# A change to a kernel

A Trainium2 kernel in Tile. Each change is traced through the code before it is run; then its result is given, and at the end why.

## The inputs

From the reference program:

~~~python
D_MODEL = 1024
BATCH = 1
SEQ = 1024
DEPTH = 1
N_MEM = 256
ATTN_HEADS = 8
ATTN_HEAD_DIM = D_MODEL // 16
DILATED_PATTERNS = ((128, 1), (512, 4), (2048, 16))
RET_HEADS = 4
RET_QK_DIM = D_MODEL // 16
RET_V_DIM = D_MODEL // 8
RET_CHUNK = 128
RET_BASE_EXP = 5
ATTN_WIDTH = ATTN_HEADS * ATTN_HEAD_DIM
RET_QK_WIDTH = RET_HEADS * RET_QK_DIM
RET_V_WIDTH = RET_HEADS * RET_V_DIM
MIX_WIDTH = ATTN_WIDTH + RET_V_WIDTH
IN_PROJ_COLS = 3 * ATTN_WIDTH + 2 * RET_QK_WIDTH + 2 * RET_V_WIDTH
MEM_HEADS = 4
MEM_HEAD_DIM = D_MODEL // MEM_HEADS
N_GROUPS = 4
EXPERTS_PER_GROUP = 8
N_EXPERTS = N_GROUPS * EXPERTS_PER_GROUP
EXPERT_TOP_K = 2
EXPERT_FF = D_MODEL // 2
MOE_BLOCK = 128
NORM_EPS = 1e-6
GN_EPS = 1e-5
NEG_INF = -1e30
kernel_name = 'hybrid_dilated_retention_hmoe_encoder'
~~~

The reference program's inputs, by name, type and shape:

~~~text
x: float32 [1, 1024, 1024]
mem: float32 [1, 256, 1024]
norm_mix_w: float32 [1, 1024]
w_in: float32 [1, 1024, 3072]
attn_q_norm_w: float32 [1, 64]
attn_k_norm_w: float32 [1, 64]
ret_decay_f: float32 [1, 4]
ret_decay_b: float32 [1, 4]
ret_gn_w: float32 [1, 512]
w_out: float32 [1, 1024, 1024]
norm_mem_w: float32 [1, 1024]
norm_memkv_w: float32 [1, 1024]
w_mq: float32 [1, 1024, 1024]
w_mkv: float32 [1, 1024, 2048]
mem_q_norm_w: float32 [1, 256]
mem_k_norm_w: float32 [1, 256]
w_mo: float32 [1, 1024, 1024]
norm_moe_w: float32 [1, 1024]
w_group: float32 [1, 1024, 4]
w_router: float32 [1, 4, 1024, 8]
w_exp_gate: float32 [1, 32, 1024, 512]
w_exp_up: float32 [1, 32, 1024, 512]
w_exp_down: float32 [1, 32, 512, 1024]
~~~

## The kernel

This version passes the check below. Parts that the changes do not touch are left out, as marked.

~~~python
import math
from contextlib import ExitStack
import concourse.bass as bass
import concourse.tile as tile
from concourse import mybir
from concourse.bass import ds
from concourse.masks import make_identity
from concourse._compat import with_exitstack
F32 = mybir.dt.float32
F32R = mybir.dt.float32r
BF16 = mybir.dt.bfloat16
I32 = mybir.dt.int32
AF = mybir.ActivationFunctionType
OP = mybir.AluOpType
AX = mybir.AxisListType.X
PSUM = bass.MemoryType.PSUM
DRAM = bass.MemoryType.DRAM
P = 128
S = 1024
D = 1024
NT = S // P
KD = D // P
NMEM = 256
NEXP = 32
# ... lines 25 to 31 left out
PADJ = 16
# ... lines 33 to 60 left out
):
# ... lines 62 to 64 left out
        if dbg is not None and name in dbg:
            nc.sync.dma_start(dbg[name], ap)
    consts = ctx.enter_context(tc.tile_pool(name="consts", bufs=1, reuse_waits="tile"))
    cur = {}
    def sm():
        return cur["small"]
# ... lines 71 to 75 left out
    def bank(tag, bufs, name):
        return cur["psum"].tile([P, 512], F32, tag=tag, bufs=bufs, name=name)
# ... lines 78 to 87 left out
        act.activation(hi, src, AF.Identity, scale=scale)
        dve.scalar_tensor_tensor(lo, src, scale, hi.bitcast(F32), op0=OP.mult, op1=OP.subtract)
    def mm3(ps, ah, al, bh, bl, first, last, **kw):
        pe.matmul(ps, ah, bh, start=first, stop=False, **kw)
        pe.matmul(ps, al, bh, start=False, stop=False, **kw)
        pe.matmul(ps, ah, bl, start=False, stop=last, **kw)
# ... lines 94 to 113 left out
        def __init__(self, src, pool_, name, scale=None):
# ... lines 115 to 156 left out
    lg = consts.tile([P, 8], F32, name="lg")
    with ExitStack() as c1:
# ... lines 159 to 161 left out
        st = c1.enter_context(tc.tile_pool(name="p1st", bufs=2, reuse_waits="tile"))
        cx = c1.enter_context(ExitStack())
        sx = cx.enter_context(tc.tile_pool(name="p1x", bufs=2, side="right", reuse_waits="tile"))
        hTh = big.tile([P, KD, S], F32R, name="hTh")
        hTl = big.tile([P, KD, S], F32R, name="hTl")
        def load_x(u):
            xt = sx.tile([P, D], F32, tag="xt", bufs=3, name=f"xt{u}")
            nc.sync.dma_start(xt, x[u * P:(u + 1) * P, :])
            return xt
        def norm_a(u):
            xt = xts.pop(u) if u in xts else load_x(u)
# ... lines 173 to 175 left out
            rs = sm().tile([P, 1], F32, tag="rs", name=f"rs{u}")
            rsqrt(rs, ss, 1, 1.0 / D, NORM_EPS, "n1")
            xn = sx.tile([P, D], F32, tag="xn", name=f"xn{u}")
            dve.tensor_scalar(xn, xt, rs, None, op0=OP.mult)
            xts["n", u] = xn
        def norm_t(u):
            xn = xts.pop(("n", u))
# ... lines 183 to 188 left out
        def proj(ps, u, w):
            us = slice(u * P, (u + 1) * P)
# ... lines 191 to 208 left out
        Wkv.scale = col_weight(memkvw, KD, "kvw_t")
# ... lines 210 to 212 left out
        def unit_qk(c, u):
# ... lines 214 to 216 left out
            def chain():
# ... lines 218 to 221 left out
                rs = sm().tile([P, 8], F32, tag="rsq", name=f"rsq{c}_{u}")
# ... lines 223 to 225 left out
            def tail():
                pt = bank("tr", 3, f"tq{c}_{u}")
# ... lines 228 to 231 left out
                us = slice(u * P, u * P + P)
# ... lines 233 to 246 left out
        def unit_rqk(c, j):
# ... lines 248 to 269 left out
            def tail():
                if not isk:
                    return
                pt = bank("tr", 3, f"tkd{f}{half}")
# ... lines 274 to 333 left out
        def attn_consts():
            tmpA, tmpF, tmpK = [st.tile([P, 512], F32, tag="po", bufs=3, name=n)[:, 0:384] for n in ("tmpA", "tmpF", "tmpK")]
            tmpI, four = tmpF.bitcast(I32), tmpK.bitcast(I32)
            for r in range(4):
                pool.iota(tmpI[32 * r:32 * r + 32, :256].rearrange("p (k r x) -> p k r x", k=2, r=4),
                          pattern=[[128, 2], [1, 4], [4, 32]], base=-64 - r, channel_multiplier=-4)
# ... lines 340 to 371 left out
        def decay_tables():
# ... lines 373 to 376 left out
            pool.iota(iti.rearrange("p (k r x) -> p k r x", k=2, r=4), pattern=[[128, 2], [1, 4], [4, 32]], base=0,
                      channel_multiplier=0)
# ... lines 379 to 442 left out
    def load_head(hd, pl, pair):
# ... lines 444 to 452 left out
        for i in range(2):
            nc.sync.dma_start(H.kd[i].bitcast(F32), kd_s[i][:, hc].rearrange("(t p) c -> p t c", p=P))
            for r in range(4):
                base = rv_s[i][256 * r:256 * r + 32, hc]
# ... lines 457 to 465 left out
        H.kv, H.W, H.py, H.sq = [None] * 4, {}, {}, {}
# ... lines 467 to 473 left out
    with ExitStack() as c2:
# ... lines 475 to 512 left out
        def v_loads_A(hp):
            for i in range(2):
                for r in range(4):
                    base = v_s[i][r, 0:32, 192 * hp:192 * hp + 192]
                    src = bass.AP(tensor=base.tensor, offset=base.offset, ap=[[768, 32], [32 * 768, 9], [1, 192]])
                    nc.sync.dma_start(vA[i][32 * r:32 * r + 32].bitcast(F32), src)
        def v_loads_B(hp):
            for i in range(2):
                for r in range(4):
                    base = v_s[i][r, PADJ:PADJ + P, 192 * hp:192 * hp + 192]
# ... lines 523 to 619 left out
        def factors_1(pr):
# ... lines 621 to 630 left out
            dve.tensor_tensor(pr.ee, n[:, None, :].to_broadcast([P, 2, 16]), pr.nn, OP.subtract)
        def factors_2(pr):
            act.activation(pr.ee, pr.ee, AF.Exp)
        def factors_3(pr):
# ... lines 635 to 640 left out
            dve.tensor_tensor(t, ee, d[:, None, :].to_broadcast([P, 2, 16]), OP.mult)
# ... lines 642 to 644 left out
        def factors_5(pr):
            pr.fT = bank("x", 1, f"rt{pr.hp}")
# ... lines 647 to 650 left out
        def scale(pr, kind, b):
            hp, t = pr.hp, pr.o["t" + kind]
            tv = t.rearrange("p (t r y) -> p t r y", t=NT, r=4) if kind == "A" else t.rearrange("p (r t y) -> p t r y", t=NT, r=4)
            ps = bank("x", 1, f"R{kind}{hp}{b}")
# ... lines 655 to 658 left out
        def finish(pr):
            hp, tA, tB = pr.hp, pr.o["tA"], pr.o["tB"]
            pool.tensor_tensor(tB.rearrange("p (r t y) -> p r t y", r=4, t=NT),
                               tA.rearrange("p (t r y) -> p r t y", r=4, t=NT),
                               tB.rearrange("p (r t y) -> p r t y", r=4, t=NT), OP.add)
# ... lines 664 to 670 left out
        at = {10: [lambda: Hs.append(load_head(0, r0, wraw_pair))]}
        def plan(n, f):
            at.setdefault(n, []).append(f)
        for hp in range(4):
# ... lines 675 to 687 left out
            for i, (kind, b) in enumerate((("A", 0), ("A", 1), ("B", 0), ("B", 1))):
                plan(n + 25 + i, lambda hp=hp, kind=kind, b=b: scale(pairs[hp], kind, b))
# ... lines 690 to 718 left out
    with ExitStack() as c3:
        open_psum(c3, "ps3")
        rc = c3.enter_context(tc.tile_pool(name="rcon", bufs=1, reuse_waits="tile"))
# ... lines 722 to 724 left out
        ones1 = rc.tile([P, 1], F32, name="ones1")
        dve.memset(ones1, 1.0)
        it = rc.tile([P, 2, 256], I32, name="it")
        dpos = rc.tile([P, 2, 256], F32, name="dpos")
        dneg = rc.tile([P, 2, 256], F32, name="dneg")
        for r in range(4):
            for ps_ in range(2):
                pool.iota(it[32 * r:32 * r + 32, ps_].rearrange("p (k r x) -> p k r x", k=2, r=4),
                          pattern=[[128, 2], [1, 4], [4, 32]], base=-128 * ps_ - r, channel_multiplier=-4)
# ... lines 734 to 736 left out
        g256 = rc.tile([P, 4], F32, name="g256")
        for f in range(2):
            rows = slice(64 * f, 64 * f + 64)
            act.activation(g256[rows], lg[rows, 4 * f:4 * f + 4], AF.Exp, scale=256.0)
        F_, B_ = slice(0, 64), slice(64, 128)
        def decay_of(H):
            dve.tensor_scalar(H.Dt, dpos, lg[:, H.hd:H.hd + 1], None, op0=OP.mult)
            dve.scalar_tensor_tensor(H.Dt, dneg, lg[:, 4 + H.hd:5 + H.hd], H.Dt, op0=OP.mult, op1=OP.add)
            act.activation(H.Dt, H.Dt, AF.Exp)
        def chunk_sum(H, c):
            ps = bank("tr", 2, f"kv{H.hd}{c}")
# ... lines 748 to 769 left out
        def ret_scores(H, c):
            hd = H.hd
            cc = slice(256 * c, 256 * c + 256)
            ps = bank("sc", 2, f"rs{hd}{c}")
            for par in range(2):
                kc = slice(256 * c + P * par, 256 * c + P * par + P)
                for j in range(2):
                    pe.matmul(ps[:, 256 * par:256 * par + 256], H.KS[:, kc], H.QQ[j][:, cc], start=j == 0, stop=j == 1)
# ... lines 778 to 782 left out
        def ret_low(H, c):
            w, wh = H.W[c]
            wl = rw.tile([P, 512], F32R, tag="wl", bufs=3, name=f"wl{H.hd}{c}")
            dve.tensor_tensor(wl, w, wh.bitcast(F32), OP.subtract)
            H.W[c] = wh, wl
        def ret_out(H, c):
            hd = H.hd
            hf, ci = divmod(c, 2)
            if ci == 0:
                H.py[hf] = bank("o", 3, f"py{hd}{hf}")
            if c == 0:
                H.yo = rw.tile([P, S], F32, tag="yo", name=f"yo_{hd}")
            cc = slice(256 * c, 256 * c + 256)
            (Sh, Sl), (wh, wl), v, qd = H.S[c], H.W.pop(c), H.v, H.qd
            dst = H.py[hf][:, 256 * ci:256 * ci + 256]
            ops = [(Sh, qd[0][:, cc]), (Sl, qd[0][:, cc]), (Sh, qd[1][:, cc])]
            for par in range(2):
                t = 2 * c + par
                pc = slice(256 * par, 256 * par + 256)
# ... lines 802 to 805 left out
        def ret_gate(H, hf):
# ... lines 807 to 809 left out
            hs = slice(512 * hf, 512 * hf + 512)
            dve.scalar_tensor_tensor(H.yo[:, hs], H.py[hf], gn[:, hd:hd + 1], H.gt[:, hs], op0=OP.mult, op1=OP.mult)
        def ret_var(H, hf):
            if hf == 0:
                H.pv = bank("va", 1, f"pv{H.hd}")
# ... lines 815 to 817 left out
        def ret_rstd(H):
            H.rs = sm().tile([P, NT], F32, tag="grs", name=f"grs{H.hd}")
            rsqrt(H.rs, H.pv[:, 0:NT], NT, 1.0 / P, GN_EPS, "gn")
        def ret_rows(H):
            ps = bank("tr", 2, f"grt{H.hd}")
            pe.transpose(ps[0:NT, 0:P], H.rs, ident)
            H.rT = sm().tile([NT, P], F32, tag="rT", name=f"grT{H.hd}")
            dve.tensor_copy(H.rT, ps[0:NT, 0:P])
        def ret_norm(H):
            hd = H.hd
            ro = rw.tile([P, S], F32, tag="ro", bufs=1, name=f"ro{hd}")
            rov = ro.rearrange("p (r t y) -> p t r y", t=NT, r=4)
            for hf in range(2):
                psR = bank("sc", 2, f"gR{hd}{hf}")
                for i in range(4):
                    c = 4 * hf + i
                    pe.matmul(psR[:, i * P:i * P + P], ident[0:NT, c:c + 1].to_broadcast([NT, P]), H.rT,
# ... lines 835 to 897 left out
    with ExitStack() as c4:
# ... lines 899 to 901 left out
        st = c4.enter_context(tc.tile_pool(name="p4st", bufs=3, reuse_waits="tile"))
        mixh = big.tile([P, KD, S], F32R, name="mixh")
        mixl = big.tile([P, KD, S], F32R, name="mixl")
        Wo.pool = whl
        for k in range(KD):
# ... lines 907 to 912 left out
        for s_ in range(16):
            c, u = divmod(s_, 8)
            us, ccol = slice(u * P, u * P + P), slice(512 * c, 512 * c + 512)
            xt = st.tile([P, 512], F32, tag="xr", name=f"xr{c}_{u}")
            nc.sync.dma_start(xt, x[us, ccol])
            ps = bank("mm", 4, f"po{c}_{u}")
            for k in range(KD):
                wh, wl = Wo.w[c][k]
                mm3(ps, mixh[:, k, us], mixl[:, k, us], wh, wl, k == 0, k == KD - 1)
# ... lines 922 to 925 left out
            dve.tensor_tensor(xt, ps, xt, OP.add)
            nc.sync.dma_start(x1_s[us, ccol], xt)
# ... lines 928 to 930 left out
    prob_s = scratch.tile([S, D], F32, name="prob_s")
    h3_s = scratch.tile([S, D], F32, name="h3_s")
    list_s = scratch.tile([NEXP * CAP, 2], F32, name="list_s")
    xlist_s = scratch.tile([NX * P, 2], F32, name="xlist_s")
    mp = ctx.enter_context(tc.tile_pool(name="moeper", bufs=1, reuse_waits="tile"))
    lists = mp.tile([P, NEXP, 2], F32, name="lists")
    idx = mp.tile([P, NEXP], I32, name="idx")
    masks = mp.tile([P, NT, 2, NEXP], F32, name="masks")
    ranks = mp.tile([P, NT, NEXP], F32, name="ranks")
    ents = mp.tile([P, NT, 2, 2], F32, name="ents")
# ... lines 941 to 944 left out
    with ExitStack() as c5:
        cv = c5.enter_context(ExitStack())
        ck = c5.enter_context(ExitStack())
        vper = cv.enter_context(tc.tile_pool(name="p5v", bufs=1, side="right", reuse_waits="tile"))
        kper = ck.enter_context(tc.tile_pool(name="p5k", bufs=1, side="right", reuse_waits="tile"))
        kT = [kper.tile([P, 8, NMEM], F32R, name=f"kT{i}") for i in range(2)]
        vT = [vper.tile([P, 8, NMEM], F32R, name=f"vT{i}") for i in range(2)]
        def row_norm(st, xt, xn, name):
            ss = sm().tile([P, 1], F32, tag="ss", name=name + "ss")
            act.activation(xn, xt, AF.Square, accum_out=ss)
            rs = sm().tile([P, 1], F32, tag="rs", name=name + "rs")
            rsqrt(rs, ss, 1, 1.0 / D, NORM_EPS, "n1")
            return rs
        def norm_rows(st, xt, name):
            xn = st.tile([P, D], F32, tag="xn", bufs=2, name=name + "xn")
# ... lines 960 to 969 stand in the diff
            return res
        def split_T(hi, lo, banks):
            for kk, ps in enumerate(banks):
                split(hi[:, 4 * kk:4 * kk + 4], lo[:, 4 * kk:4 * kk + 4], ps.rearrange("p (k t) -> p k t", k=4))
        def head_norm(st, ps, name):
            psv = ps.rearrange("p (h d) -> p h d", h=2)
            sq = st.tile([P, 512], F32, tag="sq", bufs=1, name=name + "sq")
            act.activation(sq, ps, AF.Square)
            ss = sm().tile([P, 2], F32, tag="ssm", name=name + "ss")
            dve.tensor_reduce(ss, sq.rearrange("p (h d) -> p h d", h=2), axis=AX, op=OP.add)
            rs = sm().tile([P, 2], F32, tag="rsm", name=name + "rs")
            rsqrt(rs, ss, 2, 1.0 / 256, NORM_EPS, "nm")
            kn = st.tile([P, 512], F32, tag="kn", bufs=2, name=name + "kn")
            dve.tensor_tensor(kn.rearrange("p (h d) -> p h d", h=2), psv, rs[:, :, None].to_broadcast([P, 2, 256]),
                              OP.mult)
            return kn
        def four_T(kn, name):
            pt = bank("tr", 3, name)
            for i in range(4):
                pe.transpose(pt[:, i * P:i * P + P], kn[:, i * P:i * P + P], ident)
            return pt
        with ExitStack() as c7:
            open_psum(c7, "ps7")
            wqp = c7.enter_context(tc.tile_pool(name="p7w", bufs=8, reuse_waits="tile"))
            mw_t = col_weight(memw, KD, "mw_t")
            Wq = Weights(w_mq, wqp, "wq", mw_t)
            with ExitStack() as c6:
                big = c6.enter_context(tc.tile_pool(name="p6big", bufs=1, reuse_waits="tile"))
                whl = c6.enter_context(tc.tile_pool(name="p6whl", bufs=4, reuse_waits="tile"))
                st = c6.enter_context(tc.tile_pool(name="p6st", bufs=2, reuse_waits="tile"))
# ... lines 1000 to 1003 left out
                memh = big.tile([P, KD, NMEM], F32R, name="memh")
                meml = big.tile([P, KD, NMEM], F32R, name="meml")
                xns = []
                for m in range(2):
                    xt = st.tile([P, D], F32, tag="xt", name=f"mt{m}")
                    nc.sync.dma_start(xt, mem[m * P:m * P + P, :])
                    xns.append(norm_rows(st, xt, f"mem{m}"))
                for i in range(2):
                    Wkv.split(0, i)
                for m in range(2):
                    ms = slice(m * P, m * P + P)
                    split_T(memh[:, :, ms], meml[:, :, ms], rows_T(xns[m], f"mem{m}"))
                for i in range(2, 4):
                    Wkv.split(0, i)
                def unit_key(c, m):
                    ms = slice(m * P, m * P + P)
                    ps = bank("mm", 3, f"mk{c}{m}")
                    kn = []
                    def main():
                        for k in range(KD):
                            wh, wl = Wkv.w[c][k]
                            mm3(ps, memh[:, k, ms], meml[:, k, ms], wh, wl, k == 0, k == KD - 1)
# ... lines 1026 to 1033 left out
                def unit_value(c, f2):
                    ps = bank("mm", 3, f"mv{c}{f2}")
                    def main():
                        for fi in range(2):
                            f = 2 * f2 + fi
                            fs = slice(f * P, f * P + P)
                            for k in range(KD):
                                wh, wl = Wkv.w[c][k]
                                mm3(ps[:, 256 * fi:256 * fi + 256], wh[:, fs], wl[:, fs], memh[:, k], meml[:, k],
                                    k == 0, k == KD - 1)
                    def chain():
                        f0 = 4 * (c - 2) + 2 * f2
# ... lines 1046 to 1066 left out
            st = c7.enter_context(tc.tile_pool(name="p7st", bufs=2, reuse_waits="tile"))
            Wm = Weights(w_mo, None, "wm")
            X, HH, QQ_, QP, SP_, PR, KN = {}, {}, {}, {}, {}, {}, {}
            def x1_load(u):
                X[u] = st.tile([P, D], F32, tag="xt", name=f"x1t{u}")
                nc.sync.dma_start(X[u], x1_s[u * P:u * P + P, :])
            def q_feat(u, banks):
                HH[u] = [st.tile([P, KD, P], F32R, tag=f"hh{i}", name=f"hh{i}_{u}") for i in range(2)]
                split_T(HH[u][0], HH[u][1], banks)
            def q_proj(u, c):
                ps = QP[u, c] = bank("mm", 3, f"mq{u}{c}")
                for k in range(KD):
                    wh, wl = Wq.w[c][k]
                    mm3(ps, HH[u][0][:, k], HH[u][1][:, k], wh, wl, k == 0, k == KD - 1)
            def q_norm(u, c):
                KN[u, c] = head_norm(st, QP.pop((u, c)), f"mq{u}{c}")
            def q_T(u, c):
                return four_T(KN.pop((u, c)), f"mqt{u}{c}")
            def q_split(u, c, pt):
                QQ_[u, c] = [st.tile([P, 4, P], F32R, tag=f"qT{i}", name=f"qT{i}_{u}{c}") for i in range(2)]
                split(QQ_[u, c][0], QQ_[u, c][1], pt.rearrange("p (f t) -> p f t", f=4))
            def m_scores(u, c):
                sp = SP_[u, c] = bank("sc", 2, f"ms{u}{c}")
                qh, ql = QQ_.pop((u, c))
# ... lines 1091 to 1095 left out
            def m_softmax(u, c):
                sp = SP_.pop((u, c))
                if c == 0:
                    PR[u] = st.tile([P, 4, NMEM], F32, tag="prob", name=f"prob{u}")
                prob = PR[u]
                mx = sm().tile([P, 2], F32, tag="mmx", name=f"mmx{u}{c}")
                dve.tensor_reduce(mx, sp.rearrange("p (h m) -> p h m", h=2), axis=AX, op=OP.max)
                dve.tensor_scalar(mx, mx, -1.0, None, op0=OP.mult)
                den = sm().tile([P, 2], F32, tag="mden", name=f"mden{u}{c}")
                for h in range(2):
                    act.activation(prob[:, 2 * c + h], sp[:, 256 * h:256 * h + 256], AF.Exp, bias=mx[:, h:h + 1],
                                   accum_out=den[:, h:h + 1])
                dve.reciprocal(den, den)
                dve.tensor_tensor(prob[:, 2 * c:2 * c + 2], prob[:, 2 * c:2 * c + 2],
                                  den[:, :, None].to_broadcast([P, 2, NMEM]), OP.mult)
                if c == 1:
                    nc.sync.dma_start(prob_s[u * P:u * P + P, :], PR.pop(u).rearrange("p h m -> p (h m)"))
            x1_load(0)
            x1_load(1)
            XN = {0: norm_rows(st, X.pop(0), "c0")}
            q_feat(0, rows_T(XN.pop(0), "c0"))
            XN[1] = norm_rows(st, X.pop(1), "c1")
            for u in range(NT + 1):
                if u < NT - 2:
                    x1_load(u + 2)
                tb = rows_T(XN.pop(u + 1), f"c{u + 1}") if u + 1 < NT else None
                if u < NT:
# ... lines 1123 to 1125 left out
                if tb:
                    q_feat(u + 1, tb)
                if u > 0:
                    m_scores(u - 1, 0)
                    pt = q_T(u - 1, 1)
                if u < NT:
                    q_proj(u, 1)
                if u > 0:
                    q_split(u - 1, 1, pt)
                if u < NT:
# ... lines 1136 to 1138 left out
                if u + 2 < NT:
                    XN[u + 2] = norm_rows(st, X.pop(u + 2), f"c{u + 2}")
                if u > 0:
                    m_scores(u - 1, 1)
                if u < NT:
# ... lines 1144 to 1169 left out
                nc.sync.dma_start(dst, src)
        raws = Raws()
        with ExitStack() as c8:
            open_psum(c8, "ps8")
            vwp = c8.enter_context(tc.tile_pool(name="p8vw", bufs=1, reuse_waits="tile"))
            VW = [vwp.tile([P, 8, D], F32R, name=f"VW{i}") for i in range(2)]
            rc = c8.enter_context(tc.tile_pool(name="p8con", bufs=1, reuse_waits="tile"))
            with ExitStack() as c9:
                Wm.pool = c9.enter_context(tc.tile_pool(name="p9whl", bufs=4, reuse_waits="tile"))
                moew_b = rc.tile([P, D], F32, name="moew_b")
                nc.sync.dma_start(moew_b, bass.AP(tensor=moew.tensor, offset=moew.offset, ap=[[0, P], [1, D]]))
                wr = rc.tile([P, KD, 36], F32, name="wr")
                nc.sync.dma_start(wr, w_route.rearrange("(k p) c -> p k c", p=P))
                moew_t = rc.tile([P, KD], F32, name="moew_t")
# ... lines 1184 to 1190 stand in the diff
                onesb = rc.tile([P, P], BF16, name="onesb")
                tl = rc.tile([P, 1], I32, name="tl")
# ... lines 1193 to 1200 stand in the diff
                dve.tensor_copy(tokp, ii[:, 0:NT])
                pool.iota(tl, pattern=[[0, 1]], base=S, channel_multiplier=1)
                dve.tensor_copy(lists[:, :, 0], tl.to_broadcast([P, NEXP]))
                dve.tensor_copy(xlast, tl)
                dve.memset(lists[:, :, 1], 0.0)
                nc.sync.dma_start(list_s.rearrange("(e s) c -> s e c", s=CAP), lists[0:CAP])
                macc = rc.tile([P, NEXP], BF16, name="macc")
                dve.memset(macc, 0.0)
                for c in range(2):
                    cc = slice(512 * c, 512 * c + 512)
                    for h in range(4):
                        if c == 0:
# ... lines 1213 to 1219 stand in the diff
                                mm3(ps, vT[0][:, f, ms], vT[1][:, f, ms], wh, wl, dk == 0, dk == 1)
                            split(VW[0][:, 2 * h + m, cc], VW[1][:, 2 * h + m, cc], ps)
                        if c == 0:
                            Wm.split(1, h)
            cv.close()
            raws.pools[1] = ce.enter_context(tc.tile_pool(name="ew1", bufs=EW1, side="right", reuse_waits="tile")), "ew", EW1
            st = c8.enter_context(tc.tile_pool(name="p8st", bufs=2, reuse_waits="tile"))
            XR, PT, HB, LG, RT, RS = {}, {}, {}, {}, {}, {}
            def p_load(u):
                us = slice(u * P, u * P + P)
                XR[u] = st.tile([P, D], F32, tag="xt", bufs=3, name=f"x1b{u}")
                nc.sync.dma_start(XR[u], x1_s[us, :])
                PR[u] = st.tile([P, D], F32, tag="pr", name=f"prb{u}")
                nc.sync.dma_start(PR[u], prob_s[us, :])
            def p_split(u, banks):
                PT[u] = [st.tile([P, 8, P], F32R, tag=f"pT{i}", name=f"pT{i}_{u}") for i in range(2)]
# ... lines 1236 to 1254 stand in the diff
            def logits(u):
                pl_ = LG[u] = bank("lg", 2, f"lg{u}")
# ... lines 1257 to 1292 stand in the diff
                                      ohg[:, :, None].to_broadcast([P, 4, 8]), oh[:, None, :].to_broadcast([P, 4, 8]),
# ... lines 1294 to 1310 stand in the diff
                dve.tensor_tensor(dst, pr[:, 0:NEXP], dst, OP.add)
                md = sm().tile([P, 2, NEXP], F32, tag="md", name=f"md{u}")
                dve.tensor_tensor(md, masks[:, u], dst[:, None, :].to_broadcast([P, 2, NEXP]), OP.mult)
                di = sm().tile([P, 2], I32, tag="di", name=f"di{u}")
# ... lines 1315 to 1355 stand in the diff
            pe.matmul(pc[:, 0:NEXP], onesb, macc, start=True, stop=True)
            nbi = sm().tile([P, NEXP], I32, tag="nbi", name="nbi")
            dve.tensor_scalar(nblk, pc[:, 0:NEXP], float(-CAP), 0.0, op0=OP.add, op1=OP.max)
            dve.tensor_scalar(nblk, nblk, float(P - 1), None, op0=OP.add)
            dve.tensor_copy(nbi, nblk)
            dve.tensor_scalar(nbi, nbi, 7, None, op0=OP.logical_shift_right)
            dve.tensor_copy(nblk, nbi)
            nxf = sm().tile([P, 1], F32, tag="nxf", name="nxf")
            dve.tensor_reduce(nxf, nblk, axis=AX, op=OP.add)
            dve.tensor_copy(nxi, nxf)
    if dbg is not None and dbg.get("stop") == "2":
        nc.sync.dma_start(dbg["x2"], out)
        nc.sync.dma_start(dbg["h3"], h3_s)
        nc.sync.dma_start(dbg["lists"], lists[0:CAP])
        return
    with ExitStack() as c10:
# ... lines 1372 to 1374 left out
        st = c10.enter_context(tc.tile_pool(name="est", bufs=2, reuse_waits="tile"))
        class Block:
# ... lines 1377 to 1386 left out
            def gather(self):
                pool.indirect_dma_start(out=self.xg[0:self.ns], out_offset=None, in_=h3_s,
                                        in_offset=bass.IndirectOffsetOnAxis(ap=self.ix, axis=0),
                                        bounds_check=S - 1, oob_is_err=False)
            def x_T(self):
                self.xb = []
                ns = self.ns
                for kk in range(2):
                    pt = bank("tr", 2, f"xt{self.n}{kk}")
                    for i in range(4):
                        pe.transpose(pt[:, i * ns:i * ns + ns], self.xg[0:ns, (4 * kk + i) * P:(4 * kk + i + 1) * P],
                                     ident[0:ns, 0:ns])
                    self.xb.append(pt)
            def x_split(self):
                ns = self.ns
                self.x = [st.tile([P, KD, P], F32R, tag=f"x{i}", name=f"x{i}_{self.n}") for i in range(2)]
                for kk in range(2):
                    split(self.x[0][:, 4 * kk:4 * kk + 4, 0:ns], self.x[1][:, 4 * kk:4 * kk + 4, 0:ns],
                          self.xb[kk][:, 0:4 * ns].rearrange("p (f t) -> p f t", f=4))
            def gate_up(self, pre):
                ns = self.ns
                self.ps = [bank("gu", 4, f"p{i}{self.n}") for i in range(2)]
                for i in range(8):
                    if i >= pre:
                        self.split(i)
                    h, l = self.pairs.pop(i)
                    t = i // 2
                    for j in range(2):
                        k = 4 * (t // 2) + 2 * (i % 2) + j
                        mm3(self.ps[t % 2][0:ns], self.x[0][:, k, 0:ns], self.x[1][:, k, 0:ns], h[:, j], l[:, j],
                            k == 0, k == KD - 1)
# ... lines 1418 to 1423 left out
            def h_T(self):
                ns = self.ns
                self.hb = bank("tr", 2, f"ht{self.n}")
# ... lines 1427 to 1433 left out
            def down(self):
                ns = self.ns
                self.py = [bank("y", 2, f"py{self.n}{c}") for c in range(2)]
                for k in range(4):
                    self.split(8 + k)
                    h, l = self.pairs.pop(8 + k)
# ... lines 1440 to 1442 left out
            def put(self):
                ns = self.ns
                yo = st.tile([P, D], F32, tag="yo", name=f"yo{self.n}")
                for c in range(2):
                    act.activation(yo[0:ns, 512 * c:512 * c + 512], self.py[c][0:ns], AF.Identity, scale=self.gate)
                pool.indirect_dma_start(out=out, out_offset=bass.IndirectOffsetOnAxis(ap=self.ix, axis=0),
                                        in_=yo[0:ns], in_offset=None, bounds_check=S - 1, oob_is_err=False,
                                        compute_op=OP.add)
        xgs = [st.tile([P, D], F32, tag=f"xg{i}", bufs=1, name=f"xg{i}") for i in range(2)]
# ... lines 1452 to 1485 left out
        def expert_x(wg, wu, wd, ix, gate):
# ... lines 1487 to 1493 left out
            xg = xc.tile([P, D], F32, tag="xgx", name="xgx")
# ... lines 1495 to 1505 left out
        xc = c10.enter_context(tc.tile_pool(name="xcon", bufs=1, reuse_waits="tile"))
        nx = nc.values_load(nxi[0:1, 0:1], min_val=0, max_val=NX)
        with tc.If(nx > 0):
# ... lines 1509 to 1516 left out
            dve.tensor_tensor(xrow, a, nblk, OP.subtract)
# ... lines 1518 to 1520 left out
            pool.iota(bi, pattern=[[1, NX]], base=0, channel_multiplier=0)
            dve.tensor_copy(bf, bi)
            cmpb = xc.tile([P, NX, NEXP], F32, name="cmpb")
            dve.tensor_tensor(cmpb, a[:, None, :].to_broadcast([P, NX, NEXP]),
                              bf[:, :, None].to_broadcast([P, NX, NEXP]), OP.is_le)
            dve.tensor_reduce(bf, cmpb, axis=AX, op=OP.add)
# ... lines 1527 to 1529 left out
            dve.tensor_copy(xl_[:, :, 0], xlast.to_broadcast([P, NX]))
            dve.memset(xl_[:, :, 1], 0.0)
            nc.sync.dma_start(xlist_s.rearrange("(e s) c -> s e c", s=P), xl_)
            for u in range(NT):
                dst = xc.tile([P, NEXP], F32, tag="xdst", name=f"xdst{u}")
                dve.tensor_scalar(dst, ranks[:, u], float(CAP), 65536.0, op0=OP.is_lt, op1=OP.mult)
                dve.tensor_tensor(dst, dst, ranks[:, u], OP.add)
                dve.tensor_tensor(dst, dst, xrow, OP.add)
                md = xc.tile([P, 2, NEXP], F32, tag="xmd", name=f"xmd{u}")
                dve.tensor_tensor(md, masks[:, u], dst[:, None, :].to_broadcast([P, 2, NEXP]), OP.mult)
                df = xc.tile([P, 2], F32, tag="xdf", name=f"xdf{u}")
                di = xc.tile([P, 2], I32, tag="xdi", name=f"xdi{u}")
                dve.tensor_reduce(df, md, axis=AX, op=OP.add)
                dve.tensor_copy(di, df)
                for j in range(2):
                    pool.indirect_dma_start(out=xlist_s,
                                            out_offset=bass.IndirectOffsetOnAxis(ap=di[:, j:j + 1], axis=0),
                                            in_=ents[:, u, j], in_offset=None, bounds_check=NX * P - 1,
                                            oob_is_err=False)
            with tc.For_i(0, nx, 1) as b:
                eid = nc.values_load(bi[0:1, ds(b, 1)], engines=[mybir.EngineType.SP], min_val=0, max_val=NEXP - 1)
                ent = xc.tile([P, 2], F32, tag="xent", name="xent")
                nc.sync.dma_start(ent, xlist_s[ds(b * P, P), :])
                xi = xc.tile([P, 1], I32, tag="xi", name="xi")
                dve.tensor_copy(xi, ent[:, 0:1])
                expert_x(w_gate[ds(eid, 1)].rearrange("o d f -> (o d) f"),
                       w_up[ds(eid, 1)].rearrange("o d f -> (o d) f"),
                       w_down[ds(eid, 1)].rearrange("o d f -> (o d) f"), xi, ent[:, 1:2])
_OUT_ROWS = S
def kernel(**inputs):
# ... lines 1560 to 1567 left out
    layout = {
        "x": a["x"][0].reshape(S // 4, 4, D).transpose(1, 0, 2).reshape(S, D),
        "mem": a["mem"][0],
        "mixw": cols(a["norm_mix_w"][0], KD),
# ... lines 1572 to 1577 left out
        "memw": cols(a["norm_mem_w"][0], KD),
        "memkvw": cols(a["norm_memkv_w"][0], KD),
# ... lines 1580 to 1585 left out
        "w_route": np.concatenate([a["w_router"][0].transpose(1, 0, 2).reshape(D, NEXP), a["w_group"][0]], axis=1),
# ... lines 1587 to 1596 left out
    args.append(nc.dram_tensor("out_0_dram", (_OUT_ROWS, D), _mybir.dt.float32, kind="ExternalOutput").ap())
# ... lines 1598 to 1601 left out
    return np.ascontiguousarray(y.reshape(4, S // 4, D).transpose(1, 0, 2)).reshape(1, S, D)
~~~

## The check

Each version is built for the chip and then run in the instruction-level simulator with its race detector on. The run must end, and the outputs must be finite and agree with the reference within bounds. A version can fail by a data race, a semaphore race, a deadlock, NaN or inf, wrong values, a read of memory that it has not written, or a refusal by the build. The simulator fills memory that was never written with NaN and refuses most reads of bytes that still belong to an earlier tile. Tile gives a tile its slot at its first write; tiles of one tag take their slots in the order in which the code first writes them, while other ready work may be reordered; a deadlock over slots is found when the kernel is built. The race detector takes semaphore waits and drains, with what follows from them, as order. Queue order serves between TensorE's matmuls and transposes, except in the row-tile case below; on another engine it does not order a compute instruction's write after an earlier compute instruction's read, whatever the distance. It also counts as data races, when nothing orders them, two engines on one PSUM bank and 32-partition quadrant, reads included; two matmuls from different row tiles of one tiling mode into one bank and quadrant; and two Pool instructions in which different Q7 cores both read or both write the same 16 partitions, the cores being counted from each operand's start partition. A wait on an engine's compute instruction covers its earlier compute instructions. Most reads of SBUF or PSUM bytes last written under another tensor's name are refused, padding included.

## Change 1, to the kernel above

~~~diff
--- before.py
+++ after.py
@@ -960,10 +960,10 @@
             rs = row_norm(st, xt, xn, name)
             dve.tensor_scalar(xn, xt, rs, None, op0=OP.mult)
             return xn
-        def rows_T(xn, name):
+        def rows_T(xn, name, n=3):
             res = []
             for kk in range(2):
-                ps = bank("tr", 3, f"{name}tr{kk}")
+                ps = bank("tr", n, f"{name}tr{kk}")
                 for k in range(4):
                     pe.transpose(ps[:, k * P:(k + 1) * P], xn[:, (4 * kk + k) * P:(4 * kk + k + 1) * P], ident)
                 res.append(ps)
@@ -1184,7 +1184,7 @@
                 nc.sync.dma_start(moew_t, moew.rearrange("o (k p) -> (o p) k", p=P))
                 dve.tensor_tensor(wr, wr, moew_t[:, :, None].to_broadcast([P, KD, 36]), OP.mult)
                 ii = rc.tile([P, P], I32, name="ii")
-                io8 = rc.tile([P, 8], F32, name="io8")
+                down8 = rc.tile([P, 8], F32, name="down8")
                 base_e = rc.tile([P, NEXP], F32, name="base_e")
                 tokp = rc.tile([P, NT], F32, name="tokp")
                 before = rc.tile([P, P], BF16, name="before")
@@ -1193,8 +1193,8 @@
                 dve.memset(onesb, 1.0)
                 pool.iota(ii, pattern=[[1, P]], base=0, channel_multiplier=-1)
                 dve.tensor_scalar(before, ii, 0.0, None, op0=OP.is_gt)
-                pool.iota(ii[:, 0:8], pattern=[[1, 8]], base=0, channel_multiplier=0)
-                dve.tensor_copy(io8, ii[:, 0:8])
+                pool.iota(ii[:, 0:8], pattern=[[-1, 8]], base=8, channel_multiplier=0)
+                dve.tensor_copy(down8, ii[:, 0:8])
                 pool.iota(ii[:, 0:NEXP], pattern=[[CAP, NEXP]], base=0, channel_multiplier=0)
                 dve.tensor_copy(base_e, ii[:, 0:NEXP])
                 pool.iota(ii[:, 0:NT], pattern=[[P, NT]], base=0, channel_multiplier=1)
@@ -1213,7 +1213,7 @@
                             Wm.split(0, h)
                         for m in range(2):
                             ms = slice(m * P, m * P + P)
-                            ps = bank("mm", 3, f"vw{c}{h}{m}")
+                            ps = bank("mm", 2, f"vw{c}{h}{m}")
                             for dk in range(2):
                                 f = 2 * h + dk
                                 wh, wl = Wm.w[c][f]
@@ -1236,19 +1236,19 @@
                 split_T(PT[u][0], PT[u][1], banks)
             def y_proj(u, c):
                 cc = slice(512 * c, 512 * c + 512)
-                ps = bank("mm", 3, f"y{u}{c}")
+                ps = bank("mm", 2, f"y{u}{c}")
                 for f in range(8):
                     mm3(ps, PT[u][0][:, f], PT[u][1][:, f], VW[0][:, f, cc], VW[1][:, f, cc], f == 0, f == 7)
                 return ps
+            def h_rms(u):
+                h3 = HB["n", u] = st.tile([P, D], F32, tag="h3", name=f"h3{u}")
+                RS[u] = row_norm(st, XR[u], h3, f"e{u}")
             def h_norm(u):
-                xt = XR.pop(u)
-                nc.sync.dma_start(out[u * P:u * P + P, :], xt)
-                h3 = st.tile([P, D], F32, tag="h3", name=f"h3{u}")
-                rs = RS[u] = row_norm(st, xt, h3, f"e{u}")
+                xt, h3 = XR.pop(u), HB.pop(("n", u))
                 dve.scalar_tensor_tensor(h3.rearrange("t (k p) -> t p k", k=KD), xt.rearrange("t (p k) -> t p k", k=KD),
-                                         rs, moew_b.rearrange("t (p k) -> t p k", k=KD), op0=OP.mult, op1=OP.mult)
+                                         RS[u], moew_b.rearrange("t (p k) -> t p k", k=KD), op0=OP.mult, op1=OP.mult)
                 nc.sync.dma_start(h3_s[u * P:u * P + P, :], h3)
-            def h_feat(u, banks):
+            def x_feat(u, banks):
                 hT = HB[u] = st.tile([P, KD, P], F32, tag="h3T", bufs=1, name=f"h3T{u}")
                 for kk, pt in enumerate(banks):
                     act.activation(hT[:, 4 * kk:4 * kk + 4], pt.rearrange("p (f t) -> p f t", f=4), AF.Copy)
@@ -1257,36 +1257,30 @@
                 hT = HB.pop(u)
                 for k in range(KD):
                     pe.matmul(pl_[:, 0:36], hT[:, k], wr[:, k], start=k == 0, stop=k == KD - 1)
-            def first_max(u, v, iota, width, tag, m):
+            def first_max(u, v, width, tag, m):
                 dve.tensor_reduce(m, v, axis=AX, op=OP.max)
                 t = sm().tile([P, width], F32, tag=tag + "t", name=f"{tag}t{u}")
                 mn = sm().tile([P, 1], F32, tag=tag + "m", name=f"{tag}m{u}")
                 oh = sm().tile([P, width], F32, tag=tag + "o", name=f"{tag}o{u}")
-                dve.tensor_scalar(t, v, m, -16.0, op0=OP.is_equal, op1=OP.mult)
-                dve.tensor_tensor(t, t, iota, OP.add)
-                dve.tensor_reduce(mn, t, axis=AX, op=OP.min)
+                dve.scalar_tensor_tensor(t, v, m, down8[:, 0:width], op0=OP.is_equal, op1=OP.mult)
+                dve.tensor_reduce(mn, t, axis=AX, op=OP.max)
                 dve.tensor_scalar(oh, t, mn, None, op0=OP.is_equal)
                 return oh
             def choose(u):
                 lgt = sm().tile([P, 36], F32, tag="lgt", name=f"lgt{u}")
-                dve.tensor_scalar(lgt, LG.pop(u)[:, 0:36], RS.pop(u), None, op0=OP.mult)
+                dve.tensor_copy(lgt, LG.pop(u)[:, 0:36])
                 sc = sm().tile([P, 8], F32, tag="rsc", name=f"rsc{u}")
                 gv = lgt[:, 32:36]
-                ohg = first_max(u, gv, io8[:, 0:4], 4, "fg", sc[:, 0:1])
-                eg = sm().tile([P, 4], F32, tag="eg", name=f"eg{u}")
-                dve.tensor_scalar(eg, gv, sc[:, 0:1], None, op0=OP.subtract)
-                act.activation(eg, eg, AF.Exp, accum_out=sc[:, 1:2])
+                ohg = first_max(u, gv, 4, "fg", sc[:, 0:1])
                 t84 = sm().tile([P, 8, 4], F32, tag="t84", name=f"t84{u}")
                 es = sm().tile([P, 8], F32, tag="es", name=f"es{u}")
                 dve.tensor_tensor(t84, lgt[:, 0:32].rearrange("p (g j) -> p j g", g=4),
                                   ohg[:, None, :].to_broadcast([P, 8, 4]), OP.mult)
                 dve.tensor_reduce(es, t84, axis=AX, op=OP.add)
-                oh1 = first_max(u, es, io8, 8, "f1", sc[:, 2:3])
+                oh1 = first_max(u, es, 8, "f1", sc[:, 2:3])
                 e2 = sm().tile([P, 8], F32, tag="e2", name=f"e2{u}")
                 dve.scalar_tensor_tensor(e2, oh1, -3.0e38, es, op0=OP.mult, op1=OP.add)
-                oh2 = first_max(u, e2, io8, 8, "f2", sc[:, 3:4])
-                dve.tensor_tensor(sc[:, 4:5], sc[:, 3:4], sc[:, 2:3], OP.subtract)
-                act.activation(sc[:, 4:5], sc[:, 4:5], AF.Exp)
+                oh2 = first_max(u, e2, 8, "f2", sc[:, 3:4])
                 mkf = masks[:, u]
                 for j, oh in enumerate((oh1, oh2)):
                     dve.tensor_tensor(mkf[:, j].rearrange("p (g e) -> p g e", g=4),
@@ -1294,17 +1288,25 @@
                                       OP.mult)
                 mb = RT[u] = sm().tile([P, NEXP], BF16, tag="mb", name=f"mb{u}")
                 dve.tensor_tensor(mb, mkf[:, 0], mkf[:, 1], OP.add)
-                dve.tensor_scalar(sc[:, 5:6], sc[:, 4:5], 1.0, None, op0=OP.add)
-                dve.tensor_tensor(sc[:, 5:6], sc[:, 5:6], sc[:, 1:2], OP.mult)
-                ent = ents[:, u]
+                LG["g", u] = lgt, sc
+            def gates(u):
+                lgt, sc = LG.pop(("g", u))
+                rs, ent = RS[u], ents[:, u]
+                eg = sm().tile([P, 5], F32, tag="eg", name=f"eg{u}")
+                dve.tensor_scalar(eg[:, 0:4], lgt[:, 32:36], sc[:, 0:1], None, op0=OP.subtract)
+                dve.tensor_tensor(eg[:, 4:5], sc[:, 3:4], sc[:, 2:3], OP.subtract)
+                act.activation(eg, eg, AF.Exp, scale=rs)
+                dve.tensor_reduce(sc[:, 1:2], eg[:, 0:4], axis=AX, op=OP.add)
+                dve.scalar_tensor_tensor(sc[:, 5:6], eg[:, 4:5], 1.0, sc[:, 1:2], op0=OP.add, op1=OP.mult)
                 dve.reciprocal(ent[:, 0, 1:2], sc[:, 5:6])
-                dve.tensor_tensor(ent[:, 1, 1:2], ent[:, 0, 1:2], sc[:, 4:5], OP.mult)
-                dve.tensor_copy(ent[:, :, 0], tokp[:, u:u + 1].to_broadcast([P, 2]))
+                dve.tensor_tensor(ent[:, 1, 1:2], ent[:, 0, 1:2], eg[:, 4:5], OP.mult)
+            def rank(u):
+                pr = LG["r", u] = bank("lg", 2, f"pr{u}")
+                pe.matmul(pr[:, 0:NEXP], before, RT[u], start=True, stop=False)
+                pe.matmul(pr[:, 0:NEXP], onesb, macc, start=False, stop=True)
+                pool.tensor_tensor(macc, macc, RT.pop(u), OP.add)
             def place(u):
-                mb = RT.pop(u)
-                pr = bank("lg", 2, f"pr{u}")
-                pe.matmul(pr[:, 0:NEXP], before, mb, start=True, stop=False)
-                pe.matmul(pr[:, 0:NEXP], onesb, macc, start=False, stop=True)
+                pr = LG.pop(("r", u))
                 dst = sm().tile([P, NEXP], F32, tag="dst", name=f"dst{u}")
                 dve.tensor_scalar(dst, pr[:, 0:NEXP], float(CAP), 65536.0, op0=OP.is_ge, op1=OP.mult)
                 dve.tensor_tensor(dst, dst, base_e, OP.add)
@@ -1315,41 +1317,56 @@
                 df = sm().tile([P, 2], F32, tag="df", name=f"df{u}")
                 dve.tensor_reduce(df, md, axis=AX, op=OP.add)
                 dve.tensor_copy(di, df)
+                dve.tensor_copy(ranks[:, u], pr[:, 0:NEXP])
                 for j in range(2):
                     pool.indirect_dma_start(out=list_s, out_offset=bass.IndirectOffsetOnAxis(ap=di[:, j:j + 1], axis=0),
                                             in_=ents[:, u, j], in_offset=None, bounds_check=NEXP * CAP - 1,
                                             oob_is_err=False)
-                dve.tensor_copy(ranks[:, u], pr[:, 0:NEXP])
-                dve.tensor_tensor(macc, macc, mb, OP.add)
+            def residual(u, c, ps):
+                cc = slice(512 * c, 512 * c + 512)
+                dve.tensor_tensor(XR[u][:, cc], ps, XR[u][:, cc], OP.add)
             with tc.manual_schedule():
+                for u in range(NT):
+                    pool.tensor_copy(ents[:, u, :, 0], tokp[:, u:u + 1].to_broadcast([P, 2]))
                 p_load(0)
                 p_load(1)
-                p_split(0, rows_T(PR.pop(0), "pt0"))
+                p_split(0, rows_T(PR.pop(0), "pt0", 4))
                 for u in range(NT + 1):
+                    last = u == NT
                     if u + 2 < NT:
                         p_load(u + 2)
+                    if u > 0:
+                        nc.sync.dma_start(out[(u - 1) * P:u * P, :], XR[u - 1])
                     for _ in range(2):
                         if raws.n < 4 + EW1:
                             raws.load_next()
-                    tb = rows_T(PR.pop(u + 1), f"pt{u + 1}") if u + 1 < NT else None
-                    if u < NT:
+                    if u + 1 < NT:
+                        tb = rows_T(PR.pop(u + 1), f"pt{u + 1}", 4)
+                    if u > 0:
+                        xb = rows_T(XR[u - 1], f"xt{u - 1}", 4)
+                    if not last:
                         ps = y_proj(u, 0)
+                    if u + 1 < NT:
+                        p_split(u + 1, tb)
+                    if u > 1:
+                        place(u - 2)
                     if u > 0:
+                        x_feat(u - 1, xb)
+                        h_rms(u - 1)
                         logits(u - 1)
-                    if tb:
-                        p_split(u + 1, tb)
+                        if not last:
+                            h_norm(u - 1)
+                    if not last:
+                        residual(u, 0, ps)
+                        ps = y_proj(u, 1)
                     if u > 0:
                         choose(u - 1)
-                    if u < NT:
-                        dve.tensor_tensor(XR[u][:, 0:512], ps, XR[u][:, 0:512], OP.add)
-                        ps = y_proj(u, 1)
-                    if u > 0:
-                        place(u - 1)
-                    if u < NT:
-                        dve.tensor_tensor(XR[u][:, 512:], ps, XR[u][:, 512:], OP.add)
-                        xt = XR[u]
-                        h_norm(u)
-                        h_feat(u, rows_T(xt, f"h3t{u}"))
+                        gates(u - 1)
+                        rank(u - 1)
+                    if not last:
+                        residual(u, 1, ps)
+                place(NT - 1)
+                h_norm(NT - 1)
             nc.sync.dma_start(lists[0:CAP], list_s.rearrange("(e s) c -> s e c", s=CAP))
             dve.tensor_copy(idx[0:CAP], lists[0:CAP, :, 0])
             pc = bank("lg", 2, "pcnt")
~~~

### Trace

1. The hunks, in order.
   - `rows_T` gains `n=3`, the buffer count of PSUM tag "tr".
   - The constant `io8` becomes `down8` [P, 8] F32, same size.
   - Its iota becomes `pattern=[[-1, 8]], base=8`.
   - The `vw` banks take tag "mm" with 2 buffers.
   - `y_proj` takes "mm" with 2. `h_norm` is divided into `h_rms` and `h_norm`, with `HB["n", u]` between them, and the `out` store moves out. `h_feat` is renamed `x_feat`.
   - `first_max` uses `down8` and a max. `choose` works on unscaled logits.
   - `gates` and `rank` are new, and `place` is shortened. `macc` is now added on Pool and `ents[..., 0]` is written by Pool.
   - The main loop moves the work on XR[u-1] (store, transposes, square, norm) into trip u. `place` runs at trip u+1.

2. PSUM banks in `ps8`. A [P, 512] F32 tile is 2 KiB, one bank of eight. Before, "tr" 3 + "mm" 3 + "lg" 2 = 8. After, "tr" 4 + "mm" 2 + "lg" 2 = 8. Every printed `rows_T` call in this phase passes 4, and the calls in `ps7` keep the default 3. The total closes at eight.

3. Do the "tr" slots cycle? In trip 3, `tb` takes two and `xb` takes two before either is drained. With four buffers both fit. `p_split(4, tb)` and `x_feat(2, xb)` drain them before trip 4 needs them. In trip 0 only `tb` exists, after pt0 was drained by `p_split(0, ...)`. Trip 8 has only `xb`. This closes.

4. Tag "mm" with two buffers. `y_proj(u, 0)` is read by `residual(u, 0, ps)` before `y_proj(u, 1)` is written, and that one is read by `residual(u, 1, ps)`. At most one or two are live. The vw tiles are each read by `split(VW[0]...)` directly. Closed.

5. Tag "lg". The sequence of first writes is lg0, pr0, lg1, pr1 and so on. In trip 2, lg1 takes the slot of lg0, read by the `tensor_copy` in `choose(0)` in trip 1. pr1 takes the slot of pr0, last read by `dve.tensor_copy(ranks[:, u], pr[:, 0:NEXP])` in `place(0)`, which stands before `rank(1)`. At the end `place(7)` reads pr7 before `pcnt` is written. pcnt takes the slot of lg7, already copied. Closed.

6. The selection arithmetic. `down8` is 8, 7, ..., 1. `t = (v == m) * down8` is positive only at maxima, and its max names the first maximum. Width 4 uses 8..5, still decreasing and positive. `oh` compares t with that max, which is above zero, so only one column is 1. The result equals the old first-index rule. In e2 the chosen entry becomes -3.0e38 plus es, finite.

7. Unscaled logits. `rs` is one positive number per row, so the maxima do not move. `gates` computes Exp(rs * (gv - max)) and Exp(rs * (second - first)). ScalarE takes scale as a [P, 1] pointer operand, and `scale=self.gate` already has that form. The sum over `eg[:, 0:4]` replaces `accum_out`. The reciprocal of (e + 1) * sum is the first gate, and times e the second. The values agree with the old formula.

8. Keys and coverage. `place(u - 2)` in trips 2..8 covers 0..6 and `place(NT - 1)` covers 7. `h_norm(u - 1)` in trips 1..7 covers 0..6 and the tail call covers 7. `RS[u]` is set by `h_rms` before `h_norm` and `gates` read it. `LG["g", u]` and `LG["r", u]` are set before they are popped. No key is missing.

9. Pool instructions. `macc`, `RT` and `ents` are in SBUF, so Pool may use them. Each core takes its own 16 partitions in equal ranges. The matmul reading `macc` precedes the Pool add, a dependency that Tile tracks. `tokp` is written by `dve.tensor_copy(tokp, ii[:, 0:NT])` before use. `ents[:, u, :, 0]` is complete before `place(u)` scatters it. Closed.

10. Tag "xt" in `p_load`: `XR[u] = st.tile([P, D], F32, tag="xt", bufs=3, ...)`, not touched by the diff. How many XR tiles are live when `p_load(u + 2)` is met?
    - Before the loop: x1b0 in slot 0, x1b1 in slot 1.
    - Trip 0: `p_load(2)` puts x1b2 in slot 2. XR[0] is read by both residuals, but no longer by a norm or store in this trip.
    - Trip 1: `p_load(3)` stands first. Its first writer is `nc.sync.dma_start(XR[u], x1_s[us, :])`. Slots hold x1b0, x1b1 and x1b2. x1b0 still has accessors ahead: the store `out[(u - 1) * P:u * P, :], XR[u - 1]`, `rows_T(XR[u - 1], "xt0", 4)`, `h_rms(0)` and `h_norm(0)`. x1b1 is needed by trips 1 and 2, x1b2 by trips 2 and 3. No slot is free.
    The old loop finished XR[0] inside trip 0 through `h_norm(u)` and `h_feat`, so three buffers held u, u+1 and u+2. The new loop needs four.

11. Can the load wait until slot 0 comes free? The release of x1b0 follows all its accessors. One is the store of XR[0], issued on the same sync queue behind the load of x1b3. The block stands under `tc.manual_schedule()`, so the instructions are taken in the written order. The load waits for the store, and the store stands behind the load on sync: a cycle. Were reordering of ready work allowed inside this block, the store, transposes and norms would not depend on x1b3 and the load could be delayed. The definition of that context is not printed, and its name and use speak for the written order.

12. Tag "pr", two buffers. In trip 1 `p_load(3)` wants the slot of prb1, transposed in trip 0 by `rows_T(PR.pop(u + 1), ...)`. prb2 is the only other live one. Closed. Tag "h3", two buffers: h30 is stored in trip 1, and h31 and h32 follow. "h3T" with one buffer is read by `logits` in the same trip, before the next `x_feat`. Closed.

13. Weighing. Banks, arithmetic, keys and Pool operands close. The one fault is the fourth live "xt" tile over three slots, first met at trip 1 with x1b3. In the written order it is certain, and it would be found when the kernel is built. Only reordering inside the manual block would avoid it. The forecast is a deadlock over slots.

Verdict before the run: it deadlocks (chance of passing: 10 in 100).

### Result

The version deadlocked.

~~~text
DeadlockException: Deadlock detected!
Tile x1b3_9400 (needed by I-9401, InstDMACopy from kernel.py::1231) is waiting for a slot of tag 'xt' of pool 'p8st' (bufs=3); all of that tag's slots are held by x1b0_9300, x1b1_9304, x1b2_9324.
If the tiles on a line above must be live at the same time, raise bufs= for their tag or give some of them another tag.
  line 1615, in kernel: with _tile.TileContext(nc) as tc:
~~~

## Trying a fix

Steps 10 and 11 found this fault: `x1b3`, the tile of `p_load(3)` in trip 1, meets the three "xt" slots held by `x1b0`, `x1b1` and `x1b2`. Let the load follow `h_norm(u - 1)`; that keeps `bufs=3` and needs no more SBUF.

~~~diff
--- before.py
+++ after.py
@@ -1334,6 +1334,4 @@
                 for u in range(NT + 1):
                     last = u == NT
-                    if u + 2 < NT:
-                        p_load(u + 2)
                     if u > 0:
                         nc.sync.dma_start(out[(u - 1) * P:u * P, :], XR[u - 1])
@@ -1357,4 +1355,6 @@
                         if not last:
                             h_norm(u - 1)
+                    if u + 2 < NT:
+                        p_load(u + 2)
                     if not last:
                         residual(u, 0, ps)
~~~

In trip 1 the store, transposes, square and norm of `x1b0` now precede `x1b3`, so its slot can be released. `prb3` is still loaded before trip 2 transposes it, and `x1b3` before trip 3 adds to it. Trip 0 still finds the third slot free. No pool grows and the PSUM count stays eight. What remains is a fault the deadlock hid, perhaps in the small pool, whose buffer counts are left out. Chance of passing: 87 in 100.

The patched version passed the check.

The run confirms that no slot cycle is left and that the values hold in the simulator; the patched version was not run on a chip. The patch cures the fault. It also moves the `PR` load, which the message did not ask for, and so gives up that load's early place ahead of trip u's transposes. A fourth buffer was not tried.

## Why change 1 failed

The deciding rule is that a tile needs a free slot of its tag at its first write. It is the stated behaviour of Tile, and the message applies it. Under `tc.manual_schedule()` the load evidently could not be passed over.

In the kernel before the change, `h_norm(u)` and `h_feat(u, rows_T(xt, f"h3t{u}"))` finished `XR[u]` inside trip u, so three buffers sufficed.

On a chip. The build stops while the instructions are being ordered, so no program exists and nothing reaches a chip.

The trace in hindsight. The forecast before the run was right, by the real cause. Step 11 is right in "the load waits for the store, and the store stands behind the load on sync"; that the manual block keeps the written order was inferred from the context's name, and the deadlock bears it out.

The patched version keeps the 4 + 2 + 2 banks, `down8`, the split gates and the Pool add on `macc`, so steps 2 to 9 are settled for the check.

To carry over. When a change moves a tile's last uses past a later first write of its tag, in the same loop trip or a later one, and the written order is kept, count the tiles of that tag that are live at that write, the new one included, and compare the count with `bufs`. Either more buffers or a later first write can close the gap.
